# A change to a kernel

A Trainium2 kernel in raw Bass. Each change is traced through the code before it is run; then its result is given, and at the end why.

## The inputs

From the reference program:

~~~python
D_MODEL = 1024
BATCH = 1
SEQ = 1024
DEPTH = 1
DEC_BATCH = 8
DEC_SEQ = 8
PAST_LEN = 2048
PAGE_SIZE = 128
D_MIX = D_MODEL
N_HEADS_ATT = 8
HEAD_DIM_ATT = (D_MIX // 2) // N_HEADS_ATT
ATT_W = N_HEADS_ATT * HEAD_DIM_ATT
N_IDX_HEADS = 4
IDX_DIM = 64
TOP_K_MAX = 256
Q_BLOCK = 128
N_HEADS_GDN = 4
HEAD_DIM_K = 128
HEAD_DIM_V = (D_MIX - ATT_W) // N_HEADS_GDN
GDN_K = N_HEADS_GDN * HEAD_DIM_K
GDN_V = N_HEADS_GDN * HEAD_DIM_V
CONV_W = 4
CONV_CH = 2 * GDN_K + GDN_V
CHUNK = 64
D_FF = 4 * D_MODEL
EPS = 1e-6
SPLIT_SIZES = (ATT_W, ATT_W, ATT_W, N_IDX_HEADS * IDX_DIM, IDX_DIM, N_IDX_HEADS,
               CONV_CH, N_HEADS_GDN, N_HEADS_GDN, GDN_V)
N_IN = 3 * ATT_W + N_IDX_HEADS * IDX_DIM + IDX_DIM + N_IDX_HEADS + CONV_CH + 2 * N_HEADS_GDN + GDN_V
kernel_name = 'hybrid_dsa_gated_deltanet_step'
_drawn_inputs = setup_inputs
def setup_inputs(seed: int = 0) -> dict:
    key = jax.random.key(seed)
    ks = jax.random.split(key, 24)
    f32 = jnp.float32
    nrm = lambda k, shape, s: jax.random.normal(k, shape, f32) * s
    n_pages = PAST_LEN // PAGE_SIZE
    n_used = DEC_BATCH * n_pages
    n_phys = n_used + n_used // 4
    perm = jax.random.permutation(ks[0], n_phys).astype(jnp.int32)
    page_table = perm[:n_used].reshape(DEC_BATCH, n_pages)
    dt = jnp.exp(jax.random.uniform(ks[1], (DEPTH, N_HEADS_GDN), f32, math.log(1e-3), math.log(1e-1)))
    dt_bias = dt + jnp.log(-jnp.expm1(-dt))
    a_log = jnp.log(jax.random.uniform(ks[2], (DEPTH, N_HEADS_GDN), f32, 1.0, 16.0))
    return {
        'x_prompt': nrm(ks[3], (BATCH, SEQ, D_MODEL), 1.0),
        'x_sample': nrm(ks[4], (DEC_BATCH, DEC_SEQ, D_MODEL), 1.0),
        'cache_k': nrm(ks[5], (DEPTH, n_phys, PAGE_SIZE, N_HEADS_ATT, HEAD_DIM_ATT), 1.0),
        'cache_v': nrm(ks[6], (DEPTH, n_phys, PAGE_SIZE, N_HEADS_ATT, HEAD_DIM_ATT), 1.0),
        'cache_kidx': nrm(ks[7], (DEPTH, n_phys, PAGE_SIZE, IDX_DIM), 1.0),
        'state_ssm': nrm(ks[8], (DEPTH, DEC_BATCH, N_HEADS_GDN, HEAD_DIM_K, HEAD_DIM_V), HEAD_DIM_K ** -0.5),
        'state_conv': nrm(ks[9], (DEPTH, DEC_BATCH, CONV_W - 1, CONV_CH), 1.0),
        'page_table': page_table,
        'norm_mix': 1.0 + nrm(ks[10], (DEPTH, D_MODEL), 0.02),
        'w_in': nrm(ks[11], (DEPTH, D_MODEL, N_IN), D_MODEL ** -0.5),
        'conv_w': nrm(ks[12], (DEPTH, CONV_W, CONV_CH), CONV_W ** -0.5),
        'a_log': a_log,
        'dt_bias': dt_bias,
        'norm_gdn_out': 1.0 + nrm(ks[13], (DEPTH, HEAD_DIM_V), 0.02),
        'w_out': nrm(ks[14], (DEPTH, D_MIX, D_MODEL), D_MIX ** -0.5),
        'norm_mlp': 1.0 + nrm(ks[15], (DEPTH, D_MODEL), 0.02),
        'w_up': nrm(ks[16], (DEPTH, D_MODEL, D_FF), D_MODEL ** -0.5),
        'w_down': nrm(ks[17], (DEPTH, D_FF, D_MODEL), D_FF ** -0.5),
        'norm_final': 1.0 + nrm(ks[18], (D_MODEL,), 0.02),
    }
def setup_inputs(seed=0):
    import zlib
    import numpy as np
    out = dict(_drawn_inputs(seed))
    spreads = {}
    factors = {'norm_gdn_out': 6.383, 'norm_mlp': 3.308, 'norm_final': 2.903}
    for name, (base, spread) in spreads.items():
        noise = np.random.default_rng([zlib.crc32(name.encode()), seed]).standard_normal(out[name].shape)
        drawn = base * np.exp(spread * noise) if base else spread * noise
        out[name] = __import__('jax').numpy.asarray(drawn.astype(out[name].dtype))
    for name, factor in factors.items():
        out[name] = (out[name] * factor).astype(out[name].dtype)
    return out
~~~

## The kernel

This version passes the check below. Parts that the changes do not touch are left out, as marked.

~~~python
from contextlib import ExitStack
import numpy as np
import concourse.bass as bass
from concourse import mybir
F32 = mybir.dt.float32
F32R = mybir.dt.float32r
BF16 = mybir.dt.bfloat16
I32 = mybir.dt.int32
ALU = mybir.AluOpType
ACT = mybir.ActivationFunctionType
AX_X = mybir.AxisListType.X
P = 128
D = 1024
KD = D // P
SEQ = 1024
NT = SEQ // P
DB, DS = 8, 8
NS = DB * DS
TOK = SEQ + NS
# ... lines 20 to 22 left out
H, HD = 8, 64
# ... lines 24 to 26 left out
G, DK = 4, 128
GW = G * DK
CW = 4
CC = 3 * GW
CF = CC // P
FF = 4 * D
EPS = 1e-6
# ... lines 34 to 49 left out
def constants():
    r = np.arange(P)
    row, col = r[:, None], r[None, :]
# ... lines 53 to 95 left out
    at, where = 0, {}
# ... lines 97 to 106 left out
        self.at = start
    def take(self, n):
        self.at += n
        return self.at - n
LASTING = 12053
STORES = ("kidx", "mix0", "mix1", "mix2", "mix3", "conv", "ssm", "y")
class Kernel:
    def __init__(self, nc, ctx, a):
# ... lines 115 to 120 left out
        self.arena = ctx.enter_context(nc.sbuf_tensor("arena", [P, LASTING], F32))
        self.work_ctx = ExitStack()
        ctx.callback(self.work_ctx.close)
        self.work = self.work_ctx.enter_context(nc.sbuf_tensor("work", [P, self.split - LASTING], F32))
# ... lines 125 to 129 left out
        self.banks = ctx.enter_context(nc.psum_tensor("banks", [P, 8 * 512], F32))
        self.psum = [self.banks[:, i * 512:(i + 1) * 512] for i in range(8)]
# ... lines 132 to 146 left out
        self.eps = self.view(m.take(1), 1)
# ... lines 148 to 167 left out
    def view(self, at, *dims):
        n = int(np.prod(dims))
        lo, hi, of = ((0, LASTING, self.arena) if at < LASTING else (LASTING, self.split, self.work) if at < self.split
                      else (self.split, self.words, self.upper))
        assert at + n <= hi, (at, n)
        ap = of[:, at - lo:at - lo + n]
        if len(dims) == 2:
            ap = ap.rearrange("p (a b) -> p a b", a=dims[0])
        if len(dims) == 3:
            ap = ap.rearrange("p (a b c) -> p a b c", a=dims[0], b=dims[1])
        return ap
# ... lines 179 to 183 left out
    def begin_dense_part(self):
        self.work_ctx.close()
        nc, enter = self.nc, self.ctx.enter_context
        x2 = enter(nc.sbuf_tensor("x2", [P, NT, D], F32))
# ... lines 188 to 191 left out
    def sem(self, name):
        self.in_use.append(self.nc.alloc_semaphore(name=name))
        return self.in_use[-1]
# ... lines 195 to 236 left out
def stage_norm(k, tiles, load):
# ... lines 238 to 243 left out
    stat = k.view(m.take(3 * (NT + 1)), 3, NT + 1)
    loaded = k.x_loaded
    names = ("squared", "rooted", "rstd", "normed", "turned", "kept", "rounded", "rest")
    squared, rooted, scaled, normed, turned, kept, rounded, rest = (k.sem("norm_" + n) for n in names)
    n = NT + 1
    with nc.Block() as block:
        @block.gpsimd
        def _(pool):
            for t in range(n):
                r = rows_of(t)
                for half in range(2):
                    part, cols = slice(4 * half, 4 * half + 4), slice(t * P, t * P + r)
# ... lines 256 to 287 left out
        def _(dve):
# ... lines 289 to 296 left out
            def keep(t):
# ... lines 298 to 301 left out
                for half in range(2):
                    src = k.psum[2 * (t % 2) + half][:, :].rearrange("p (f n) -> p f n", f=4)[:, :, 0:r]
# ... lines 304 to 321 left out
class Threshold:
# ... lines 323 to 335 left out
        self.ready, self.tallied = {}, {}
    def place(self, i):
        rows, sc = self.scores[i]
# ... lines 339 to 342 left out
        rows, sc = self.scores[i]
# ... lines 344 to 352 left out
        rows = self.scores[tiles[0]][0]
# ... lines 354 to 358 left out
    def choose_lane(self, dve, tiles, n):
        part = slice(tiles[0], tiles[-1] + 1)
        rows = self.scores[tiles[0]][0]
# ... lines 362 to 373 left out
        self.ready[tiles[0]] = self.n_chosen
    def finish(self, dve, tiles, prefix, sem, n):
# ... lines 376 to 381 left out
        part, rows = slice(tiles[0], tiles[-1] + 1), self.scores[tiles[0]][0]
# ... lines 383 to 425 left out
def stage_mixer_projection(k):
# ... lines 427 to 451 left out
    xc = k.view(k.xc_at, CF, SEQ + CW - 1)
# ... lines 453 to 497 left out
    items = [(t, c, min(512, (t + 1) * P - c), f)
# ... lines 499 to 521 left out
    with nc.Block() as block:
# ... lines 523 to 547 left out
        def _(pool):
            def send_staged(n):
                kind, f, _, _ = tiles[n]
                pool.wait_ge(kept, kept_at[n, 2])
# ... lines 552 to 557 left out
            def add_taps(f, c):
                i = 3 * f + c
                w = c_pieces[c][1]
                for j in range(1, CW):
# ... lines 562 to 565 left out
                    pool.tensor_tensor(acc, acc, tap[(CW * i + j) % NTAP][:, 0:w], ALU.add).then_inc(added, 1)
            def low(n):
                pool.wait_ge(w_hi, n + 1)
                cols = tiles[n][3]
                pool.tensor_tensor(k.fw_lo[:, n % 2, :, 0:cols], raw[:, :, 0:cols], k.fw_hi[:, n % 2, :, 0:cols], ALU.subtract).then_inc(w_lo, 1)
            low(0)
            low(1)
            for n in range(NF + 1):
                if n and n + 1 < NF:
                    low(n + 1)
                if n == 0:
                    pool.wait_ge(kept, kept_at[0, 2])
# ... lines 578 to 599 left out
        def _(pe):
            def product(n, j):
# ... lines 602 to 606 left out
                if s >= NB:
                    pe.wait_ge(kept, kept_at[(s - NB) // 3, (s - NB) % 3])
# ... lines 609 to 612 left out
            def turn(n, j):
# ... lines 614 to 618 left out
                pe.wait_ge(kept, kept_at[n, 2])
# ... lines 620 to 624 left out
                else:
                    src = (smp[n % 2] if kind == "c" else qiT[:, f, SEQ:TOK] if kind == "qi" else stage[n % 2][0:cols, SEQ:TOK])
                    last = pe.transpose(bank[0:NS, 0:cols], src, k.c["ident"][0:cols, 0:cols])
                last.then_inc(turned, 1)
            def prompt_scores(i):
# ... lines 630 to 632 left out
                if (t, c) == (FIRST_SEL, 0):
                    pe.wait_ge(kept, kept_at[1 + f, 2])
# ... lines 635 to 640 left out
            def sample_prep():
                pe.wait_ge(p_summed, 2 * len(items))
# ... lines 643 to 715 left out
        def _(act):
# ... lines 717 to 722 left out
            def keep(n, j):
# ... lines 724 to 728 left out
                if kind == "c":
                    if j == 0:
# ... lines 731 to 737 left out
                        act.activation(xc[:, f, 0:CW - 1], k.eps.to_broadcast([P, CW - 1]), ACT.Copy, scale=0.0).then_inc(kept, 1)
                    if j < 2:
                        act.copy(xc[:, f, CW - 1 + at:CW - 1 + at + w], bank[:, 0:w]).then_inc(kept, 1)
                    else:
                        act.copy(xc[:, f, CW - 1 + at:CW - 1 + SEQ], bank[:, 0:SEQ - at]).then_inc(kept, 1)
                        act.copy(smp[n % 2], bank[:, SEQ - at:w]).then_inc(kept, 1)
                elif kind == "qi":
                    act.copy(qiT[:, f, at:at + w], bank[:, 0:w]).then_inc(kept, 1)
                else:
# ... lines 747 to 753 left out
                    act.activation(stage[n % 2][0:cols, at:at + w], bank[0:cols, 0:w], ACT.Copy,
                                   scale=HD ** -0.5 if kind == "q" else 1.0).then_inc(kept, 1)
# ... lines 756 to 785 left out
            def taps(f, c):
                i = 3 * f + c
                at, w = c_pieces[c]
                act.wait_ge(kept, kept_at[FIRST_C + f, 2])
                for j in range(CW):
# ... lines 791 to 795 left out
                    act.activation(tap[(CW * i + j) % NTAP][:, 0:w], xc[:, f, at + j:at + j + w], ACT.Copy, scale=k.conv_w[:, f, j:j + 1]).then_inc(tapped, 1)
            def silu(f, c):
# ... lines 798 to 800 left out
                act.activation(xc[:, f, at:at + w], tap[CW * i % NTAP][:, 0:w], ACT.Silu).then_inc(silued, 1)
# ... lines 802 to 827 left out
        def _(dve):
            def sum_heads(i):
                t, c, w, f = items[i]
                for par in range(2):
                    h, n = 2 * f + par, 2 * i + par
                    src, sc = k.psum[4 + 2 * (i % 2) + par][:, 0:w], k.scP[t][:, c:c + w]
                    dve.wait_ge(p_relued, n + 1)
                    if h == 0:
                        dve.tensor_scalar(sc, src, w_half[:, t, h:h + 1], None, ALU.mult).then_inc(p_summed, 1)
                    else:
                        dve.wait_ge(p_summed, n)
                        dve.scalar_tensor_tensor(out=sc, in0=src, scalar=w_half[:, t, h:h + 1], in1=sc, op0=ALU.mult, op1=ALU.add).then_inc(p_summed, 1)
                if f == 1 and c + w == (t + 1) * P:
                    own = k.scP[t][:, t * P:(t + 1) * P]
                    dve.wait_ge(p_summed, 2 * i + 2)
                    dve.tensor_tensor(own, own, k.c["score_causal"], ALU.add).then_inc(masked, 1)
# ... lines 844 to 849 left out
            def sample_lay():
# ... lines 851 to 858 left out
                for g in range(2):
                    dve.reduce_sum(w_row[:, g:g + 1], w_pick[g], AX_X).then_inc(s_prep, 1)
# ... lines 861 to 878 left out
            def own_scores():
                dve.wait_ge(s_summed, 10)
                dve.tensor_tensor(scS[0:NS, PAST:LS], k.psum[6][0:NS, 0:NS], k.c["score_new"][0:NS, :], ALU.add).then_inc(masked, 1)
# ... lines 882 to 923 left out
def stage_conv(k):
    nc, a = k.nc, k.a
    xc = k.view(k.xc_at, CF, SEQ + CW - 1)
    n_all = NT + 1
    m = Map(k.spare_at)
    k.qkvS = k.view(m.take(CF * NS), CF, NS)
    k.gates = k.view(m.take(4 * n_all * G), 4, n_all * G)
    k.small_at = m.at
    m = Map(k.free_at)
    k.lengths = L = Lengths(k)
# ... lines 934 to 946 left out
    with nc.Block() as block:
# ... lines 948 to 965 left out
        def _(pe):
            for f in range(CF):
                last = pe.transpose(k.psum[f // 4][0:CW - 1, (f % 4) * P:(f % 4 + 1) * P], xc[:, f, SEQ:SEQ + CW - 1], k.c["ident"])
            for f in range(CF):
                last = pe.transpose(k.psum[4 + f // 6][:, (f % 6) * NS:(f % 6 + 1) * NS], k.psC[0:NS, f * P:(f + 1) * P], k.c["ident"][0:NS, 0:NS])
            pe.wait_ge(landed, 16)
            n = DB * (CW - 1)
# ... lines 973 to 988 stand in the diff
            act.wait_ge(gate_s, 2)
            act.activation(w[2], w[1], ACT.Exp, scale=-1.0).then_inc(gate_s, 1)
            act.activation(w[3], ab[:, :, G:2 * G], ACT.Exp, scale=-1.0).then_inc(gate_s, 1)
# ... lines 992 to 1000 stand in the diff
        def _(dve):
            L.prepare(dve)
            dve.memset(ab, 0.0).then_inc(gate_v, 1)
            dve.wait_ge(gate_v, 1)
# ... lines 1005 to 1007 left out
            dve.tensor_tensor(w[0], ab[:, :, 0:G], k.a_row[:, G:2 * G].unsqueeze(1).to_broadcast([P, n_all, G]), ALU.add).then_inc(gate_v, 1)
# ... lines 1009 to 1012 left out
            g, beta, lnb = (k.gates[:, i, :].rearrange("p (t h) -> p t h", h=G) for i in range(3))
            dve.wait_ge(gate_s, 6)
            dve.scalar_tensor_tensor(out=w[6], in0=w[0], scalar=0.0, in1=w[4], op0=ALU.max, op1=ALU.add).then_inc(gate_v, 1)
            dve.tensor_scalar(lnb, w[5], -1.0, None, ALU.mult)
            dve.tensor_scalar(w[3], w[3], 1.0, None, ALU.add).then_inc(gate_v, 1)
            dve.wait_ge(gate_v, 6)
            dve.scalar_tensor_tensor(out=g, in0=w[6], scalar=-1.0, in1=alog.unsqueeze(1).to_broadcast([P, n_all, G]),
                                     op0=ALU.mult, op1=ALU.mult)
            dve.reciprocal(beta, w[3])
# ... lines 1022 to 1025 left out
            for j in range(CW):
                wj = k.conv_w[:, :, j:j + 1].unsqueeze(3).to_broadcast([P, CF, DB, DS])
                if j >= 2:
                    dve.wait_ge(tapped_s, n)
                dve.tensor_tensor(t4[0 if j else 1], xs4[:, :, :, j:j + DS], wj, ALU.mult).then_inc(tapped_s, 1)
                n += 1
                if j:
# ... lines 1033 to 1100 stand in the diff
                pool.tensor_tensor(zi, zi, k.gdn_row.rearrange("p h d -> p (h d)"), ALU.mult)
            pool.wait_ge(z_silu, 5)
# ... lines 1103 to 1113 stand in the diff
            act.activation(k.psZ[0:NS, :], k.psZ[0:NS, :], ACT.Silu).then_inc(z_silu, 1)
# ... lines 1115 to 1136 stand in the diff
    k.AQ = [k.view(m.take(512), G, P) for _ in range(NT + 1)]
    k.KD = [k.view(m.take(512), G, P) for _ in range(NT + 1)]
    k.temp_at = (m.take(8 * 512), k.hT_at)
    k.sq_at = m.take(512)
    assert m.at <= k.words, m.at
# ... lines 1142 to 1148 stand in the diff
    k.stat_at = m.take(3 * n)
# ... lines 1150 to 1155 stand in the diff
        @staticmethod
        def tensor(pe):
            gf = flat(g)
            pe.matmul(k.psum[0][:, 0:np_], k.c["tri"], gf[:, 0:np_], start=True, stop=True)
            pe.matmul(k.psum[0][:, np_:n], k.c["tri_s"], gf[:, np_:n], start=True, stop=True)
            pe.matmul(k.psum[1][:, 0:np_], k.c["ones"], gf[:, 0:np_], start=True, stop=True)
            pe.matmul(k.psum[1][:, np_:n], k.c["block_s"], gf[:, np_:n], start=True, stop=True)
            pe.wait_ge(base, 1)
            pe.matmul(k.psum[2][:, 0:DB * G], k.c["ones"][0:NS, :], k.gb[0:NS].rearrange("p b h -> p (b h)"), start=True, stop=True).then_inc(summed, 1)
        @staticmethod
        def vector(dve):
            dve.tensor_tensor(k.gb[0:NS], k.c["in_batch"][0:NS].unsqueeze(2).to_broadcast([NS, DB, G]),
                              g[0:NS, NT:NT + 1, :].to_broadcast([NS, DB, G]), ALU.mult).then_inc(base, 1)
            dve.wait_ge(summed, 1)
            dve.tensor_copy(flat(k.decay_sum), k.psum[0][:, 0:n]).then_inc(base, 1)
            dve.tensor_copy(flat(k.gl), k.psum[1][:, 0:n]).then_inc(base, 1)
            dve.wait_ge(base, 3)
# ... lines 1173 to 1186 stand in the diff
    return Steps
PAIRS = [(0, 1), (2, 3), (4, 5), (6, 7), (8,)]
def stage_chunks(k):
    nc = k.nc
    S = 2
# ... lines 1192 to 1198 stand in the diff
    decayed, low_made = k.sems("ch_decayed", S), k.sems("ch_low_made", S)
    levels = lambda t: LEVELS if t < NT else S_LEVELS
    steps = LEVELS
    def bank(s, i, r):
        return k.psum[4 * s + i].rearrange("p (h n) -> p h n", h=G)[0:r, :, 0:r]
    with nc.Block() as block:
        @block.tensor
        def _(pe):
            for i, pair in enumerate(PAIRS):
                for s, t in enumerate(pair):
# ... lines 1209 to 1211 left out
                    for part, b in ((1, 0), (2, 1)):
                        for h in range(G):
                            last = pe.transpose(k.psum[4 * s + b][0:r, h * P:(h + 1) * P], gdn_view(k, t, part)[:, h, :], k.c["ident"])
                    last.then_inc(turned[s], 1)
                    pe.wait_ge(spread[s], i + 1)
                    for b, mask in ((2, "low_big"), (3, "up_big")):
                        mask = k.b[mask if t < NT else mask + "_s"][0:r, 0:r].unsqueeze(1).to_broadcast([r, G, r])
                        pe.matmul(bank(s, b, r), k.c["ones"][0:r, 0:r], TG[s][0:r, :, 0:r], start=True, stop=False)
                        last = pe.matmul(bank(s, b, r), k.b["ident"][0:r, 0:r], mask, start=False, stop=True)
                    last.then_inc(decay[s], 1)
                for s, t in enumerate(pair):
                    r = rows_of(t)
                    pe.wait_ge(kept[s], i + 1)
# ... lines 1225 to 1230 left out
                for l in range(steps):
                    for s, t in enumerate(pair):
# ... lines 1233 to 1267 left out
        def _(act):
            for i, pair in enumerate(PAIRS):
                for s, t in enumerate(pair):
                    r = rows_of(t)
                    act.wait_ge(decay[s], i + 1)
                    for h in range(G):
                        act.activation(Lm[s][0:r, h, 0:r], bank(s, 2, r)[:, h, :], ACT.Exp, scale=-1.0, bias=k.gcb[0:r, t, h:h + 1])
                        last = act.activation(k.AQ[t][0:r, h, 0:r], bank(s, 3, r)[:, h, :], ACT.Exp, bias=k.ngc[0:r, t, h:h + 1])
                    last.then_inc(decayed[s], 1)
                for s, t in enumerate(pair):
# ... lines 1278 to 1283 left out
        def _(pool):
            for i, pair in enumerate(PAIRS):
                for s, t in enumerate(pair):
                    r = rows_of(t)
                    ident, low = (c[0:r, 0:r].unsqueeze(1).to_broadcast([r, G, r]) for c in (k.c["ident"], k.b["first_low"]))
# ... lines 1289 to 1293 left out
                    pool.tensor_tensor(ZM[s][0:r, G:2 * G, 0:r], TG[s][0:r, :, 0:r], ident, ALU.add).then_inc(low_made[s], 1)
        @block.vector
        def _(dve):
            for i, pair in enumerate(PAIRS):
                for s, t in enumerate(pair):
                    r = rows_of(t)
                    tri = k.c["tri" if t < NT else "tri_s"][0:r, 0:r].unsqueeze(1).to_broadcast([r, G, r])
# ... lines 1301 to 1303 left out
                    dve.tensor_tensor(TG[s][0:r, :, 0:r], tri, g[0:r, t, :].unsqueeze(2).to_broadcast([r, G, r]), ALU.mult).then_inc(spread[s], 1)
                for s, t in enumerate(pair):
                    r = rows_of(t)
                    wide = lambda x: x[0:r, t, :].unsqueeze(2).to_broadcast([r, G, P])
                    kk, vv = (k.psum[4 * s + b][0:r, :].rearrange("p (h n) -> p h n", h=G) for b in (0, 1))
                    dve.wait_ge(turned[s], i + 1)
                    if i:
# ... lines 1311 to 1317 stand in the diff
                    dve.wait_ge(decayed[s], i + 1)
                    L, A = Lm[s][0:r, :, 0:r], k.AQ[t][0:r, :, 0:r]
                    dve.tensor_tensor(L, bank(s, 0, r), L, ALU.mult)
                    dve.tensor_tensor(A, bank(s, 1, r), A, ALU.mult).then_inc(built[s], 1)
                for l in range(steps):
                    for s, t in enumerate(pair):
# ... lines 1324 to 1327 left out
                        if l == 0:
                            ident = k.c["ident"][0:r, 0:r].unsqueeze(1).to_broadcast([r, G, r])
                            up = k.b["level"][0:r, 0:r].unsqueeze(1).to_broadcast([r, G, r])
                            dve.tensor_tensor(X[s][0:r, :, 0:r], bank(s, 2, r), up, ALU.mult).then_inc(first[s], 1)
                            dve.wait_ge(first[s], i + 1)
                            dve.tensor_tensor(ZM[s][0:r, 0:G, 0:r], X[s][0:r, :, 0:r], ident, ALU.add).then_inc(grown[s], 1)
                            continue
                        mask = k.b["level"][0:r, l * P:l * P + r].unsqueeze(1).to_broadcast([r, G, r])
                        dve.tensor_tensor(X[s][0:r, :, 0:r], bank(s, 2, r), mask, ALU.mult).then_inc(masked[s], 1)
                    for s, t in enumerate(pair):
# ... lines 1338 to 1344 left out
                        dve.tensor_tensor(zm, zm, y, ALU.add).then_inc(grown[s], 1)
def stage_scan(k):
    nc, a = k.nc, k.a
    mix = k.view(k.hT_at, KD, TOK)
    z = k.view(k.z_at, NT, G, DK)
    zS = k.psZ[0:NS, :].rearrange("p (h d) -> p h d", h=G)
    m = Map(k.temp_at[0])
    S0 = k.view(m.take(DB * G * DK), DB * G, DK)
    m = Map(k.temp_at[1])
    S = [k.view(m.take(512), G, DK) for _ in range(2)]
    vnew = [k.view(m.take(512), G, DK) for _ in range(2)]
    o = [k.view(m.take(512), G, DK) for _ in range(2)]
    sq = k.view(m.take(512), G, DK)
    masked = [k.psC[:, i * DB * NS:(i + 1) * DB * NS] for i in range(3)]
    units = [(part, h) for part in (1, 0) for h in range(G)]
    assert len(units) == NT
# ... lines 1361 to 1367 stand in the diff
    mask_sem, with_state, vm_sem, kvS, addS = (k.sem("sc_" + n) for n in ("mask", "with_state", "vmask", "kvS", "addS"))
    heads = lambda b: b.rearrange("p (h n) -> p h n", h=G)
    n_all = NT + 1
    with nc.Block() as block:
# ... lines 1372 to 1380 left out
        def _(pe):
            def turn(t):
                r = rows_of(t)
                src = o[t % 2] if t < NT else oS
                pe.wait_ge(gated, t + 1)
                if t:
                    pe.wait_ge(kept, t)
                for h in range(G):
                    last = pe.transpose(k.psum[7][:, h * P:h * P + r], src[0:r, h, :], k.c["ident"][0:r, 0:r])
                last.then_inc(turned, 1)
            for t in range(NT):
# ... lines 1392 to 1402 left out
                part, h = units[t]
                pe.wait_ge(mask_sem, t + 1)
                for b in range(DB):
                    last = pe.matmul(k.psum[4 if part else 5][0:NS, h * DK:(h + 1) * DK], masked[t % 3][:, b * NS:(b + 1) * NS],
# ... lines 1407 to 1419 left out
            for h in range(G):
                last = pe.matmul(k.psum[6][0:NS, h * DK:(h + 1) * DK], k.AQ[NT][0:NS, h, 0:NS], k.uS[0:NS, h, :], start=True, stop=True)
# ... lines 1422 to 1428 left out
                          start=True, stop=True).then_inc(kvS, 1)
            turn(NT)
        @block.scalar
        def _(act):
# ... lines 1433 to 1439 stand in the diff
        def _(dve):
            def output(t, q_bank, a_bank, out, sqr, zz):
                r = rows_of(t)
                wide = lambda x: x.unsqueeze(2).to_broadcast([r, G, DK])
# ... lines 1444 to 1449 left out
                dve.tensor_tensor(out, heads(k.psum[q_bank])[0:r], wide(k.egc[0:r, t, :]), ALU.mult).then_inc(faded, 1)
                dve.wait_ge(av, t + 1)
                dve.wait_ge(faded, t + 1)
                dve.tensor_tensor(out, out, heads(k.psum[a_bank])[0:r], ALU.add).then_inc(outs, 1)
                dve.wait_ge(outs, t + 1)
                if t:
# ... lines 1456 to 1463 stand in the diff
                dve.wait_ge(normed, t + 1)
                dve.tensor_tensor(out, out, wide(stat[0:r, 2, t * G:(t + 1) * G]), ALU.mult).then_inc(gated, 1)
            cm = k.b["columns"].rearrange("p (b n) -> p b n", b=DB)
            def mask(u):
                part, h = units[u]
                if u >= 3:
                    dve.wait_ge(with_state, u - 2)
                dve.tensor_tensor(masked[u % 3].rearrange("p (b n) -> p b n", b=DB), cm,
                                  gdn_view(k, NT, part)[:, h, :].unsqueeze(1).to_broadcast([P, DB, NS]), ALU.mult).then_inc(mask_sem, 1)
            dve.memset(S[0], 0.0).then_inc(state, 1)
            mask(0)
            for t in range(NT):
                old, new = S[t % 2], S[(t + 1) % 2]
                dve.wait_ge(state, t + 1)
                dve.tensor_tensor(new, old, k.egl[:, t, :].unsqueeze(2).to_broadcast([P, G, DK]), ALU.mult).then_inc(fade, 1)
# ... lines 1479 to 1481 left out
                dve.tensor_tensor(vnew[t % 2], gdn_view(k, t, 2), heads(k.psum[0]), ALU.subtract).then_inc(vn, 1)
                dve.wait_ge(kv, t + 1)
                dve.wait_ge(fade, t + 1)
                dve.tensor_tensor(new, new, heads(k.psum[2]), ALU.add).then_inc(state, 1)
                if t + 1 < len(units):
                    mask(t + 1)
                output(t, 1, 3, o[t % 2], sq, z[:, t])
# ... lines 1489 to 1491 left out
            dve.tensor_tensor(k.uS[0:NS], k.uS[0:NS], heads(k.psum[4])[0:NS], ALU.subtract).then_inc(vn, 1)
            dve.wait_ge(vn, NT + 1)
            for h in range(G):
                last = dve.tensor_tensor(vnm[0:NS, h, :].rearrange("p (b d) -> p b d", b=DB),
                                         k.uS[0:NS, h, :].unsqueeze(1).to_broadcast([NS, DB, DK]),
                                         k.c["in_batch"][0:NS].unsqueeze(2).to_broadcast([NS, DB, DK]), ALU.mult)
# ... lines 1498 to 1501 left out
            for n in range(2 * G):
                h, half = n // 2, n % 2
                part = S0v[:, 4 * half:4 * half + 4, h, :]
                dve.wait_ge(kvS, n + 1)
                dve.tensor_tensor(part, part, eg[:, 4 * half:4 * half + 4, h].unsqueeze(2).to_broadcast([P, 4, DK]), ALU.mult).then_inc(fadeS, 1)
                dve.wait_ge(fadeS, n + 1)
                dve.tensor_tensor(part, part, k.psum[n % 4].rearrange("p (b v) -> p b v", b=4), ALU.add).then_inc(addS, 1)
KV_RING = 4
class PageStream:
# ... lines 1511 to 1520 left out
    def load(self, q, n, cache, ring, sems):
        it, c, b2 = self.units[n]
        for p in range(4):
            at = (2 * it + b2) * NPG + 4 * c + p
            page = q.value_load(self.k.table[0:1, at:at + 1], min_val=0, max_val=cache.shape[1] - 1)
            src = cache[0, bass.ds(page, 1), :, :, :].rearrange("a p h d -> p (a h d)")
            q.dma_start(ring[n % KV_RING][:, p, :], src).then_inc(sems[n % KV_RING], 16)
# ... lines 1528 to 1533 left out
def stage_prompt_attention(k):
# ... lines 1535 to 1546 left out
    wide = [k.psC[:, i * P:(i + 1) * P] for i in range(2)]
    wideT = [k.psC[:, (2 + i) * P:(3 + i) * P] for i in range(2)]
    inv = k.psC[:, 4 * P:4 * P + 2 * n_items].rearrange("p (n h) -> p n h", h=2)
    second = k.psC[:, 5 * P:6 * P].bitcast(BF16)
    mix = k.view(k.hT_at, KD, TOK)
    items = [(t, hp) for t in range(NT) for hp in range(H // 2)]
# ... lines 1553 to 1556 left out
    laid, scores, maxed, lowered, exped, inverted, widened, turned, kept_v, kept_a, made, out = (k.sem("pa_" + n) for n in names)
# ... lines 1558 to 1570 left out
    with nc.Block() as block:
# ... lines 1572 to 1588 left out
        def _(pe):
# ... lines 1590 to 1602 left out
            def turn(n):
# ... lines 1604 to 1617 left out
                pe.transpose(k.psum[bank_of(at)][:, 0:P], wide[n % 2], k.c["ident"]).then_inc(turned, 1)
# ... lines 1619 to 1668 left out
        def _(dve):
            def maxes(n):
# ... lines 1671 to 1678 left out
                for i in range(2):
                    dve.tensor_tensor_reduce(out=prob[n % 2][:, i, 0:w], in0=k.banks[:, i * 1024:i * 1024 + w], in1=mask[:, 0:w], scale=1.0,
                                             scalar=NEG_SCORE, op0=ALU.add, op1=ALU.max, accum_out=top[:, n, i:i + 1]).then_inc(maxed, 1)
                dve.wait_ge(maxed, 2 * (n + 1))
                dve.tensor_scalar(low[:, n, :], top[:, n, :], -1.0, None, ALU.mult).then_inc(lowered, 1)
            def widen(n):
                dve.wait_ge(exped, 2 * (n + 1))
                dve.reciprocal(inv[:, n, :], tot[:, n, :]).then_inc(inverted, 1)
                dve.wait_ge(inverted, n + 1)
                if n >= 2:
                    dve.wait_ge(turned, place[(n - 2, "R", 0)] + 1)
                dve.tensor_copy(wide[n % 2].rearrange("p (h d) -> p h d", h=2), inv[:, n, :].unsqueeze(2).to_broadcast([P, 2, HD])).then_inc(widened, 1)
# ... lines 1691 to 1714 left out
def stage_sample_attention(k):
    nc = k.nc
    IT = DB // 2
# ... lines 1718 to 1722 left out
    S = [k.view(m.take(LS), LS) for _ in range(2)]
# ... lines 1724 to 1728 left out
    stat = k.psC[:, 512:512 + 3 * IT].rearrange("p (a b) -> p a b", a=3)
# ... lines 1730 to 1737 left out
    with nc.Block() as block:
# ... lines 1739 to 1870 left out
        def _(act):
# ... lines 1872 to 1883 left out
            for m in range(PAIRS_ALL):
# ... lines 1885 to 1892 left out
                if c == NCH - 1:
                    act.wait_ge(maxed, it + 1)
                    act.activation(S[it % 2], S[it % 2], ACT.Exp, bias=stat[:, 0, it:it + 1], accum_out=stat[:, 1, it:it + 1]).then_inc(exped, 1)
        @block.vector
        def _(dve):
# ... lines 1898 to 1912 left out
            def lay_output(it):
                dve.wait_ge(o_turned, it + 1)
                for h in range(H):
                    lo, p = (h % 2) * HD, h // 2
                    src = k.psum[7][lo:lo + HD, p * P:(p + 1) * P].rearrange("d (b n) -> d b n", b=2)[:, :, h * DS:(h + 1) * DS]
# ... lines 1918 to 1953 left out
def stage_output_projection(k):
# ... lines 1955 to 1957 left out
    NP = 2 * GT
# ... lines 1959 to 1964 left out
    stat = k.view(m.take(3 * (NT + 1)), 3, NT + 1)
# ... lines 1966 to 1970 left out
     squared, rooted, scaled, normed, turned, kept, rounded, rest) = (k.sem("op_" + n) for n in names)
# ... lines 1972 to 1982 left out
    with (nc.sbuf_tensor("op_raw", [P, RING, D], F32) as raw, nc.sbuf_tensor("op_w_hi", [P, RING, D], F32R) as whi,
# ... lines 1984 to 2062 left out
        def _(dve):
# ... lines 2064 to 2069 left out
            def scale(t):
# ... lines 2071 to 2077 left out
            def keep(t):
# ... lines 2079 to 2082 left out
                for half in range(2):
                    part = slice(4 * half, 4 * half + 4)
                    src = k.psum[NP + half][:, :].rearrange("p (f n) -> p f n", f=4)[:, :, 0:r]
                    g = k.g_mlp[:, part].unsqueeze(2).to_broadcast([P, 4, r])
                    dve.tensor_tensor(tmp[half][:, :, 0:r], src, g, ALU.mult).then_inc(kept, 1)
                for half in range(2):
                    part, cols = slice(4 * half, 4 * half + 4), slice(t * P, t * P + r)
# ... lines 2090 to 2094 left out
            for g in range(NG + 1):
                for f in range(KD):
                    if g in (1, NG) and f == 0:
                        dve.wait_ge(x_landed, 16 if g == 1 else 32)
                    for j in range(NP if g and f == 0 else 0):
                        t, i = GT * (g - 1) + j // 2, j % 2
                        r = rows_of(t)
                        part = k.x2[t][0:r, i * 512:(i + 1) * 512]
# ... lines 2103 to 2113 left out
def stage_mlp(k):
# ... lines 2115 to 2120 left out
    up_hi, up_lo, down_hi, down_lo, upped, relued, squared, hid_hi, hid_lo, downed, added = (k.sem("ml_" + n) for n in names)
# ... lines 2122 to 2126 left out
    gain_landed, summed, rooted, inv, done = (k.sem("fn_" + n) for n in ("gain_landed", "summed", "rooted", "inv", "done"))
# ... lines 2128 to 2131 left out
    with ExitStack() as ctx:
# ... lines 2133 to 2136 left out
        stat = k.view(m.take(3 * (NT + 1)), 3, NT + 1)
# ... lines 2138 to 2243 left out
        def _(dve):
# ... lines 2245 to 2267 left out
            for kind, f in steps:
                if kind == "down":
                    coming = 2 * f + 2
                    for n in range(ND * f, ND * (f + 1)):
# ... lines 2272 to 2277 left out
                        part = x2[t][0:r, i * 512:(i + 1) * 512]
# ... lines 2279 to 2350 left out
~~~

## The check

Each version is built for the chip and then run in the instruction-level simulator with its race detector on. The run must end, and the outputs must be finite and agree with the reference within bounds. A version can fail by a data race, a semaphore race, a deadlock, NaN or inf, wrong values, a read of memory that it has not written, or a refusal by the build. The simulator fills memory that was never written with NaN and refuses most reads of bytes that still belong to an earlier tile.

## Change 1, to the kernel above

~~~diff
--- before.py
+++ after.py
@@ -973,16 +973,15 @@
             for f in range(CF):
                 last = pe.transpose(k.psum[3][:, f * n:(f + 1) * n], state[0:n, f * P:(f + 1) * P], k.c["ident"][0:n, 0:n])
             last.then_inc(turned, 1)
-            pe.wait_ge(L.zeroed, 6)
-            for n, item in enumerate(L.prompt):
-                L.sum(pe, k.psum[6], n, item, n == 0, n == len(L.prompt) - 1)
+            for n in range(len(L.prompt)):
+                L.sum(pe, n)
         @block.scalar
         def _(act):
             act.wait_ge(turned, 1)
             for i in range(3):
                 act.copy(tail[0:CW - 1, i * 512:(i + 1) * 512], k.psum[i][0:CW - 1, :]).then_inc(tails, 1)
-            for n, item in enumerate(L.prompt):
-                L.square(act, n, item)
+            for n in range(len(L.prompt)):
+                L.square(act, n)
             act.wait_ge(gate_v, 4)
             act.activation(alog, k.a_row[:, 0:G], ACT.Exp).then_inc(gate_s, 1)
             act.activation(w[1], w[0], ACT.Abs).then_inc(gate_s, 1)
@@ -992,9 +991,6 @@
             act.wait_ge(gate_s, 4)
             act.activation(w[4], w[2], ACT.Ln, bias=1.0).then_inc(gate_s, 1)
             act.activation(w[5], w[3], ACT.Ln, bias=1.0).then_inc(gate_s, 1)
-            act.wait_ge(L.summed, len(L.prompt))
-            act.wait_ge(L.zeroed, 6)
-            L.take_root(act, k.psum[6], 512)
             act.wait_ge(tapped_s, 7)
             act.activation(k.qkvS.rearrange("p f n -> p (f n)"), tap[1].rearrange("p f n -> p (f n)"), ACT.Silu)
         @block.vector
@@ -1033,68 +1029,56 @@
                     dve.wait_ge(tapped_s, n)
                     dve.tensor_tensor(tap[1], tap[1], tap[0], ALU.add).then_inc(tapped_s, 1)
                     n += 1
-            L.invert(dve, 0, 512)
 def gdn_view(k, t, part):
     if t == NT:
         return k.qkvS[:, part * G:(part + 1) * G, :]
     return k.view(k.xc_at, CF, SEQ + CW - 1)[:, part * G:(part + 1) * G, t * P:(t + 1) * P]
 class Lengths:
-    KEY_ROW = 32
     def __init__(self, k):
         xc = k.view(k.xc_at, CF, SEQ + CW - 1)
-        self.prompt = [(xc[:, f, j * 512:(j + 1) * 512], 512, (f % G) * 2 + j + (0 if f < G else self.KEY_ROW))
-                       for f in range(2 * G) for j in range(2)]
-        self.sample = [(k.qkvS[:, part * G:(part + 1) * G, :].rearrange("p f n -> p (f n)"), G * NS, 2 * G + part * self.KEY_ROW)
-                       for part in range(2)]
-        self.n_rows = 2 * G + 1
-        self.rows = self.KEY_ROW + self.n_rows
+        self.k, self.n = k, (NT + 1) * G
+        self.prompt = [(xc[:, f, j * 512:(j + 1) * 512], f, j) for f in range(2 * G) for j in range(2)]
         m = Map(k.lengths_at)
         self.sq = [k.view(m.take(512), 512) for _ in range(4)]
-        self.root = k.view(m.take(512), 512)
-        self.inv = [k.view(m.take(512), 512), k.view(m.take(G * NS), G * NS)]
-        self.pick = [k.view(m.take(2 * self.rows), 2 * self.rows) for _ in range(2)]
-        self.spread = k.view(m.take(2 * self.n_rows * P), 2 * self.n_rows, P)
-        self.eps = k.view(m.take(1), 1)
+        self.sq_s = [k.view(m.take(512), G, P) for _ in range(2)]
+        self.size, self.log_size, self.inverse, self.root = (k.view(m.take(self.n), NT + 1, G) for _ in range(4))
         assert m.at <= k.words
+        self.bank = k.psum[6]
         self.zeroed, self.squared, self.summed = k.sem("l2_zeroed"), k.sem("l2_squared"), k.sem("l2_summed")
-        self.rooted, self.inverted = k.sem("l2_rooted"), k.sem("l2_inverted")
+    def column(self, part, t, h):
+        at = part * self.n + t * G + h
+        return self.bank[:, at:at + 1]
+    def of(self, part):
+        return self.bank[:, part * self.n:(part + 1) * self.n].rearrange("p (t h) -> p t h", h=G)
     def prepare(self, dve):
         for part in range(2):
-            dve.memset(self.pick[part], 0.0).then_inc(self.zeroed, 1)
-        dve.memset(self.eps[0:self.KEY_ROW, :], EPS * DK).then_inc(self.zeroed, 1)
-        dve.memset(self.eps[self.KEY_ROW:2 * self.KEY_ROW, :], EPS).then_inc(self.zeroed, 1)
-        dve.wait_ge(self.zeroed, 2)
-        for part in range(2):
-            dve.memset(self.pick[part][:, self.rows - 1:self.rows], 1.0 if part else float(DK)).then_inc(self.zeroed, 1)
-    def square(self, act, n, item):
-        src, w, row = item
+            dve.memset(self.sq_s[part], 0.0).then_inc(self.zeroed, 1)
+    def square(self, act, n):
         if n >= 4:
             act.wait_ge(self.summed, n - 3)
-        act.activation(self.sq[n % 4][:, 0:w], src, ACT.Square).then_inc(self.squared, 1)
-    def sum(self, pe, bank, n, item, start, stop):
-        src, w, row = item
-        one = self.pick[row // self.KEY_ROW][:, self.rows - 1 - row:2 * self.rows - 1 - row]
+        act.activation(self.sq[n % 4], self.prompt[n][0], ACT.Square).then_inc(self.squared, 1)
+    def square_sample(self, act, part):
+        act.wait_ge(self.zeroed, 2)
+        act.activation(self.sq_s[part][:, :, 0:NS], self.k.qkvS[:, part * G:(part + 1) * G, :], ACT.Square).then_inc(self.squared, 1)
+    def sum(self, pe, n):
+        _, f, j = self.prompt[n]
         pe.wait_ge(self.squared, n + 1)
-        pe.matmul(bank[0:self.rows, 0:w], one, self.sq[n % 4][:, 0:w], start=start, stop=stop).then_inc(self.summed, 1)
-    def take_root(self, act, bank, w):
-        act.activation(self.root[0:self.rows, 0:w], bank[0:self.rows, 0:w], ACT.Sqrt, bias=self.eps[0:self.rows, :]).then_inc(self.rooted, 1)
-    def invert(self, dve, which, w):
-        dve.wait_ge(self.rooted, which + 1)
-        dve.reciprocal(self.inv[which][0:self.rows, 0:w], self.root[0:self.rows, 0:w]).then_inc(self.inverted, 1)
+        for i in range(4):
+            last = pe.matmul(self.column(f // G, 4 * j + i, f % G), self.sq[n % 4][:, i * P:(i + 1) * P], self.k.c["ones"][:, 0:1],
+                             start=True, stop=True)
+        last.then_inc(self.summed, 1)
+    def sum_sample(self, pe, part):
+        pe.wait_ge(self.squared, len(self.prompt) + part + 1)
+        for h in range(G):
+            last = pe.matmul(self.column(part, NT, h), self.sq_s[part][:, h, :], self.k.c["ones"][:, 0:1], start=True, stop=True)
+        last.then_inc(self.summed, 1)
 def stage_l2norm(k, gates):
     nc = k.nc
     L = k.lengths
-    ready, wide, scaled = (k.sem("l2_" + n) for n in ("ready", "wide", "scaled"))
-    items = [(0, item) for item in L.prompt] + [(1, item) for item in L.sample]
-    NPI = len(L.prompt)
     z, z_silu = k.view(k.z_at, NT * GW), k.sem("l2_z_silu")
     with nc.Block() as block:
         @block.gpsimd
         def _(pool):
-            for part in range(2):
-                at = part * L.KEY_ROW
-                pool.tensor_copy(L.spread[0:L.rows, part * L.n_rows:(part + 1) * L.n_rows, :],
-                                 k.c["ident"][0:L.rows, at:at + L.n_rows].unsqueeze(2).to_broadcast([L.rows, L.n_rows, P])).then_inc(ready, 1)
             for i in range(NT):
                 pool.wait_ge(z_silu, i // 2 + 1)
                 zi = z[:, i * GW:(i + 1) * GW]
@@ -1103,11 +1087,8 @@
             pool.tensor_tensor(k.psZ[0:NS, :], k.psZ[0:NS, :], k.gdn_row[0:NS].rearrange("p h d -> p (h d)"), ALU.mult)
         @block.scalar
         def _(act):
-            for i, item in enumerate(L.sample):
-                L.square(act, NPI + i, item)
-            act.wait_ge(L.summed, NPI + len(L.sample))
-            act.wait_ge(L.inverted, 1)
-            L.take_root(act, k.psum[3], G * NS)
+            for part in range(2):
+                L.square_sample(act, part)
             gates.scalar(act)
             for i in range(4):
                 act.activation(z[:, i * 1024:(i + 1) * 1024], z[:, i * 1024:(i + 1) * 1024], ACT.Silu).then_inc(z_silu, 1)
@@ -1115,22 +1096,11 @@
         @block.tensor
         def _(pe):
             gates.tensor(pe)
-            for i, item in enumerate(L.sample):
-                L.sum(pe, k.psum[3], NPI + i, item, i == 0, i == len(L.sample) - 1)
-            pe.wait_ge(ready, 2)
-            for n, (which, (src, w, row)) in enumerate(items):
-                if n >= 4:
-                    pe.wait_ge(scaled, n - 3)
-                pe.wait_ge(L.inverted, which + 1)
-                pe.matmul(k.psum[4 + n % 4][:, 0:w], L.spread[0:L.rows, row // L.KEY_ROW * L.n_rows + row % L.KEY_ROW, :],
-                          L.inv[which][0:L.rows, 0:w], start=True, stop=True).then_inc(wide, 1)
+            for part in range(2):
+                L.sum_sample(pe, part)
         @block.vector
         def _(dve):
             gates.vector(dve)
-            L.invert(dve, 1, G * NS)
-            for n, (which, (src, w, row)) in enumerate(items):
-                dve.wait_ge(wide, n + 1)
-                dve.tensor_tensor(src, src, k.psum[4 + n % 4][:, 0:w], ALU.mult).then_inc(scaled, 1)
             gates.vector_last(dve)
 def stage_gates(k):
     m = Map(k.free_at)
@@ -1142,7 +1112,9 @@
     m = Map(k.small_at)
     n = (NT + 1) * G
     k.uS = k.view(m.take(512), G, P)
-    k.decay_sum, k.gcb, k.ngc, k.egc, k.ebc, k.ekd, k.egl, k.gl, k.t1 = (k.view(m.take(n), NT + 1, G) for _ in range(9))
+    k.decay_sum, k.gcb, k.ngc, k.egc, k.ebc, k.ekd, k.egl, k.gl, k.t1, k.bnk, k.eps_q = (k.view(m.take(n), NT + 1, G) for _ in range(11))
+    L = k.lengths
+    all_summed = len(L.prompt) + 2
     k.gb = k.view(m.take(DB * G), DB, G)
     k.eglS = k.view(m.take(DB * G), DB * G)
     k.o_at = m.take(512)
@@ -1150,6 +1122,7 @@
     assert m.at <= k.split, m.at
     g, beta, lnb = (k.gates[:, i, :].rearrange("p (t h) -> p t h", h=G) for i in range(3))
     summed, base, diff, done = k.sem("gt_summed"), k.sem("gt_base"), k.sem("gt_diff"), k.sem("gt_exp")
+    logged, sized, inverted = k.sem("gt_logged"), k.sem("gt_sized"), k.sem("gt_inverted")
     np_ = NT * G
     flat = lambda x: x.rearrange("p t h -> p (t h)")
     class Steps:
@@ -1173,14 +1146,30 @@
             dve.tensor_tensor(flat(k.gcb), flat(k.decay_sum), flat(lnb), ALU.add).then_inc(diff, 1)
             dve.tensor_scalar(flat(k.ngc), flat(k.decay_sum), -1.0, None, ALU.mult).then_inc(diff, 1)
             dve.tensor_tensor(flat(k.t1), flat(k.gl), flat(k.decay_sum), ALU.subtract).then_inc(diff, 1)
+            dve.wait_ge(L.summed, all_summed)
+            dve.tensor_scalar(L.size, L.of(1), EPS, None, ALU.add).then_inc(sized, 1)
+            dve.tensor_scalar(k.eps_q, L.of(0), EPS, EPS * DK, ALU.add, ALU.mult)
+            dve.wait_ge(sized, 1)
+            dve.reciprocal(L.inverse, L.size).then_inc(inverted, 1)
+            dve.wait_ge(inverted, 1)
+            dve.tensor_tensor(flat(L.inverse), flat(L.inverse), flat(beta), ALU.mult).then_inc(inverted, 1)
         @staticmethod
         def vector_last(dve):
+            dve.wait_ge(logged, 2)
+            dve.wait_ge(diff, 1)
+            dve.tensor_tensor(flat(k.gcb), flat(k.gcb), flat(L.log_size), ALU.subtract)
+            dve.tensor_tensor(flat(k.bnk), flat(beta), flat(L.root), ALU.mult)
             dve.wait_ge(done, 1)
-            dve.tensor_tensor(flat(k.ebc), flat(k.egc), flat(beta), ALU.mult)
+            dve.wait_ge(inverted, 2)
+            dve.tensor_tensor(flat(k.ebc), flat(k.egc), flat(L.inverse), ALU.mult)
         @staticmethod
         def scalar(act):
+            act.wait_ge(L.summed, all_summed)
+            act.activation(L.log_size, L.of(1), ACT.Ln, bias=k.eps).then_inc(logged, 1)
             act.wait_ge(diff, 3)
             act.activation(flat(k.egc), flat(k.decay_sum), ACT.Exp).then_inc(done, 1)
+            act.wait_ge(logged, 1)
+            act.activation(L.root, L.log_size, ACT.Exp, scale=-0.5).then_inc(logged, 1)
             act.activation(flat(k.egl), flat(k.gl), ACT.Exp)
             act.activation(flat(k.ekd), flat(k.t1), ACT.Exp)
             act.activation(k.eglS, k.psum[2][:, 0:DB * G], ACT.Exp)
@@ -1192,7 +1181,6 @@
     t_at = [Map(at) for at in k.temp_at]
     kbe, vb, Lm, X, TG = ([k.view(m.take(512), G, P) for m in t_at] for _ in range(5))
     ZM = [k.view(m.take(1024), 2 * G, P) for m in t_at]
-    beta = k.gates[:, 1, :].rearrange("p (t h) -> p t h", h=G)
     g = k.gates[:, 0, :].rearrange("p (t h) -> p t h", h=G)
     names = ("spread", "turned", "decay", "kept", "gram", "built", "first", "x_made", "masked", "y_made", "grown", "solved", "left")
     (spread, turned, decay, kept, gram, built, first, x_made, masked, y_made, grown, solved, left) = (k.sems("ch_" + n, S) for n in names)
@@ -1311,7 +1299,7 @@
                         dve.wait_ge(solved[s], i)
                     dve.tensor_tensor(kbe[s][0:r], kk, wide(k.ebc), ALU.mult)
                     dve.tensor_tensor(k.KD[t][0:r], kk, wide(k.ekd), ALU.mult)
-                    dve.tensor_tensor(vb[s][0:r], vv, wide(beta), ALU.mult).then_inc(kept[s], 1)
+                    dve.tensor_tensor(vb[s][0:r], vv, wide(k.bnk), ALU.mult).then_inc(kept[s], 1)
                 for s, t in enumerate(pair):
                     r = rows_of(t)
                     dve.wait_ge(gram[s], i + 1)
@@ -1361,7 +1349,7 @@
     vnm = k.view(k.temp_at[1], G, DB * DK)
     oS, sqS = k.view(k.o_at, G, DK), k.view(k.sq_at, G, DK)
     stat = k.view(k.stat_at, 3, (NT + 1) * G)
-    fade, fadeS = k.sem("sc_fade"), k.sem("sc_fadeS")
+    fade, fadeS, summed = k.sem("sc_fade"), k.sem("sc_fadeS"), k.sem("sc_summed")
     names = ("ws", "qs", "vnew", "av", "kv", "state", "scaled", "out", "sq", "sum", "root", "inv", "norm", "gated", "turned", "kept")
     (ws, qs, vn, av, kv, state, faded, outs, sqd, sm, root, inv, normed, gated, turned, kept) = (k.sem("sc_" + n) for n in names)
     landed, out_sem = k.sem("sc_landed"), k.stored["ssm"]
@@ -1433,7 +1421,7 @@
             for t in range(n_all):
                 r = rows_of(t)
                 act.wait_ge(sm, t + 1)
-                act.activation(stat[0:r, 1, t * G:(t + 1) * G], stat[0:r, 0, t * G:(t + 1) * G], ACT.Sqrt, scale=1.0 / DK, bias=k.eps[0:r, :]).then_inc(root, 1)
+                act.activation(stat[0:r, 1, t * G:(t + 1) * G], stat[0:r, 0, t * G:(t + 1) * G], ACT.Sqrt).then_inc(root, 1)
                 act.wait_ge(turned, t + 1)
                 act.copy(mix[:, KD // 2:KD, t * P:t * P + r], heads(k.psum[7])[:, :, 0:r]).then_inc(kept, 1)
         @block.vector
@@ -1456,8 +1444,11 @@
                     dve.wait_ge(sm, t)
                 dve.tensor_tensor(sqr, out, out, ALU.mult).then_inc(sqd, 1)
                 dve.wait_ge(sqd, t + 1)
-                dve.reduce_sum(stat[0:r, 0, t * G:(t + 1) * G], sqr, AX_X).then_inc(sm, 1)
+                dve.reduce_sum(stat[0:r, 0, t * G:(t + 1) * G], sqr, AX_X).then_inc(summed, 1)
                 dve.tensor_tensor(out, out, zz, ALU.mult).then_inc(normed, 1)
+                dve.wait_ge(summed, t + 1)
+                dve.scalar_tensor_tensor(out=stat[0:r, 0, t * G:(t + 1) * G], in0=stat[0:r, 0, t * G:(t + 1) * G], scalar=1.0 / DK,
+                                         in1=k.eps_q[0:r, t, :], op0=ALU.mult, op1=ALU.add).then_inc(sm, 1)
                 dve.wait_ge(root, t + 1)
                 dve.reciprocal(stat[0:r, 2, t * G:(t + 1) * G], stat[0:r, 1, t * G:(t + 1) * G]).then_inc(inv, 1)
                 dve.wait_ge(inv, t + 1)
~~~

### Trace

1. Hunks in order.
 - Conv PE, ACT and DVE: `L.sum` and `L.square` lose their items, and `wait_ge(L.zeroed, 6)`, `take_root` and DVE's `invert` go. Bank 6, `squared` and `summed` are touched.
 - `Lengths`: row-picking gives way to per-token columns in `psum[6]`. `sq_s`, `size`, `log_size` and `inverse` are new, and `root` is redefined.
 - `stage_l2norm`: `spread`, `wide` and `scaled` are removed, so q and k stay unnormalised. The sample squares and sums are added.
 - `stage_gates`: `bnk`, `eps_q`, and semaphores `logged`, `sized`, `inverted`. `gcb` and `ebc` change.
 - `stage_chunks`: `vb` uses `k.bnk`.
 - `stage_scan`: `Sqrt` drops its bias and scale, and a DVE instruction adds `eps_q` under `sc_summed`.

2. Columns and shapes. `self.n` = 9*4 = 36. Item n=0 is f=0, j=0: part 0, h 0, t 0..3, columns 0, 4, 8, 12. Item 7 is f=3, j=1: t 4..7, h 3, columns 19, 23, 27, 31. Item 15 is f=7, j=1: part 1, columns 55, 59, 63, 67. Samples take 32..35 and 68..71. All 72 columns are written once, inside one 512-column bank. Each matmul has stationary `sq[n % 4][:, i*P:(i+1)*P]`, 128 by 128, and moving `ones[:, 0:1]`, giving [128,1] with tokens on partitions, which matches `t`. Both operands are fp32 in SBUF and the output is in PSUM.

3. Does each `start=True` in bank 6 destroy earlier columns? The Trainium skill's PSUM page says `first_mm` clears bits and leaves data. Every column is complete after one matmul, so nothing has to accumulate afterwards. The sums survive.

4. Does bank 6 survive until the next block? Printed conv transposes go to banks 0..2 (`f // 4`), to 4 and 5 (`4 + f // 6`), and to 3. `gates.tensor` writes 0, 1 and 2. The spreading matmuls that used 4..7 are deleted. No printed instruction overwrites bank 6 before its readers.

5. Ring of squares. n=4 waits `summed` 1, so matmul group 0 has read slot 0. n=15 waits 12, covering item 11 in slot 3. The PE waits `squared` n+1. `last.then_inc` sits on the fourth matmul, and matmuls complete in program order, so it covers all four.

6. Samples. `prepare` does two memsets, `zeroed` = 2, and `square_sample` waits for 2. It then writes columns 0..63 of each head. The PE reads 128 columns, of which 64..127 are the memset zeros. No NaN enters. `squared` reaches 17 and 18, and the PE waits 17 and 18. `summed` ends at 16+2 = 18 = `all_summed`. The removed `zeroed` 6 has no remaining waiter.

7. Can the block deadlock? ACT squares both samples before its first wait on `summed`. The PE needs `base` 1 from DVE's first instruction, then issues its group with `summed` of the gates, then the samples. DVE reaches `wait_ge(L.summed, 18)` only after the three `diff` increments. ACT needs `diff` 3 and `logged` 1, both already produced. `vector_last` needs `logged` 2, `done` 1 and `inverted` 2; none depends on a later DVE instruction. Pool waits on `z_silu` only up to 5, with four loop increments plus the sample one. No cycle.

8. DVE dependencies. `size` to reciprocal: `sized` 1. Reciprocal to multiply: `inverted` 1. Multiply to `ebc`: `inverted` 2. `gcb` in place: `diff` 1 is its own writer, as first increment of that queue, and `logged` 2 covers both `log_size` and `root`. `egc` is covered by `done` 1. On ACT, `root` reads `log_size` after `logged` 1. `bnk` and `eps_q` are read only in later blocks.

9. PSUM reads of bank 6. DVE issues `tensor_scalar(L.size, L.of(1), ...)` and `tensor_scalar(k.eps_q, L.of(0), ...)` after `summed` 18. ACT issues `activation(L.log_size, L.of(1), ACT.Ln, ...)` after the same value. Nothing orders ACT against DVE, and the two can read the same bank and quadrants together. The PSUM page says that read against read on a bank and quadrant also raises a collision on the chip. The check here is a simulator with a race detector; two reads have no conflicting bytes, and neither can change what the other gets there. Whether it counts read pairs of a bank is not shown. The suspicion stays open.

10. Algebra for keys. With r² = sum of k² + EPS, define ũ = u/r. Then ũ_i = (beta/r)v − (beta/r²)·egc·k_i S − Σ(beta/r²)·decay·(k_i·k_j)ũ_j. The code has `bnk` = beta·exp(−0.5 ln r²) on v. `ebc` = egc·beta/r² multiplies `kk`. `gcb` − ln r² is the bias of `Lm`. `KD` with raw k times ũ equals the normalised key times u, so the state is right. The output's `AQ` with raw k times ũ is consistent too.

11. Algebra for queries. The old inverse was 1/sqrt(DK(ss+EPS)), so the new o is larger by sqrt(DK(ss+EPS)). The norm then needs mean(o²) + EPS·DK(ss+EPS). `eps_q` is (ss+EPS)·(EPS·DK) and the added instruction forms sum/DK + `eps_q`. The unbiased root matches. `k.eps` for `Ln` is [P,1]; its fill is not printed, but it was the scan's root bias.

12. Padding rows of the sample tile. ss = 0 gives ln(1e-6), root 1000, inverse 1e6, all finite. Consumers slice `[0:r]` with r = 64.

13. Scan semaphores. `reduce_sum` raises `summed` to t+1, DVE waits t+1, and writes stat in place with `sm` t+1, which ACT awaits. For t=0 and t=8 the counts are 1 and 9. At t≥1 `wait_ge(sm, t)` still follows the reduction of t−1, so `sqr` is free. `sc_summed` differs from `sc_sum`. The operands are SBUF, equal shape [r, 4].

14. Space. `Lengths` takes 2048 + 1024 + 144 = 3216 words, less than the old total near 5797. The small map grows by 72 words under `assert m.at <= k.split`; `k.split` is left out, so the total cannot be formed. Removed `beta` in `stage_chunks` has no printed use left.

15. Weighing. Counts, columns, the rescaling and the added waits all agree. The riskiest new access is the double read of bank 6 by ACT and DVE; its data is closed against the PE by `wait_ge(L.summed, all_summed)` on both queues, but not between the readers. If the detector counts reading pairs, a bank conflict would come first; the unseen space margin ranks behind it. The forecast is a pass with that reservation.

Verdict before the run: it passes the check (chance of passing: 66 in 100).

### Result

The version failed with a data race.

~~~text
PsumBankConflict: PSUM bank conflict (core 0): Activation READ(banks) and the earlier DVE READ(banks) both use PSUM bank 6, partitions 0-31, and nothing orders them: the earlier instruction is DVE instruction #621 and engine Activation is only synchronized with DVE instructions through #614.
Prior Instruction I-8029 : DVE TensorScalarPtr out=[dt.float32@work_set+18888:[[19643, 128], [1, 36]]] in=[dt.float32@banks_set+3072:[[4096, 128], [1, 36]], 0.000001, 0.000128] op0=AluOpType.add reverse0=False op1=AluOpType.mult reverse1=False apply_transpose=False is_tensor_scalar_addr=False is_scalar_tensor_tensor=False is_tensor_tensor_scan=False negate_second_output=False 
Current Instruction I-7986 : ACT Activation wait:S[l2_summed]>=18 out=[dt.float32@upper_set+18812:[[21504, 128], [1, 36]]] in=[dt.float32@banks_set+3108:[[4096, 128], [1, 36]], dt.float32@arena_set+3348:[[12053, 128], [1, 1]], 1, 0] func=ActivationFunctionType.Ln  update:S[gt_logged]++1
~~~

## Trying a fix

Step 9 found it: Activation's `ACT.Ln` read of `L.of(1)` and DVE #621, the `k.eps_q` read of `L.of(0)`, share bank 6, partitions 0-31, while Activation is synchronized only through #614. `L.size` already holds `L.of(1)` plus `EPS` in SBUF, so Activation needs no bank read.

~~~diff
--- before.py
+++ after.py
@@ -1165,6 +1165,6 @@
         @staticmethod
         def scalar(act):
-            act.wait_ge(L.summed, all_summed)
-            act.activation(L.log_size, L.of(1), ACT.Ln, bias=k.eps).then_inc(logged, 1)
+            act.wait_ge(sized, 1)
+            act.activation(L.log_size, L.size, ACT.Ln).then_inc(logged, 1)
             act.wait_ge(diff, 3)
             act.activation(flat(k.egc), flat(k.decay_sum), ACT.Exp).then_inc(done, 1)
~~~

Both reads of bank 6 now sit on DVE, and `sized` 1 orders the write of `L.size` before the logarithm. DVE reaches that increment without anything ACT produces after its sample squares, so no cycle forms. The counts of `logged` and `sized` stay 1 per producer, and no space is added. The value is the same sum. What remains is a second fault hidden behind the first, in the scan's new instruction or in accuracy with unnormalised keys. Chance of passing: 84 in 100.

The patched version passed the check.

The run confirms that taking the logarithm from `L.size` removes the conflict, and that no second fault follows in this check; the patched version was not run on a chip. The patch cures the fault and keeps the change's scheme whole. It gives up one overlap: ACT's `Ln` now starts only after DVE has written `L.size`. That the value stays the same rests on the left-out fill of `k.eps`, likely `EPS`.

## Why change 1 failed

The Trainium skill's PSUM page gives the rule: a ScalarE read with a VectorE read on one bank and quadrant raises `PSUM_COLLISION`, at disjoint columns too, and mostly returns wrong data, so a chip is harmed if the two overlap. The checker counts such a pair as well. Before the change ACT's `take_root` was the reader of the sums, and DVE's `invert` read `self.root` in SBUF after `rooted`.

The trace in hindsight. Step 9 found the exact pair, quoted the page's rule that read against read collides, then weakened it with "two reads have no conflicting bytes" and left it open. Step 15 turned that into a pass "with that reservation", ranking an established violation below clean algebra. The check's list does not say whether a bank conflict between two reads counts; that it does is shown by the message. For the chip the page and the two identical `L.summed` waits were enough.

Step 8 is loose: it calls `diff` 1 the "first increment of that queue". DVE raises `base` and other semaphores earlier; it is the first increment of `diff`, which does cover the `gcb` write.

The counts in steps 2, 5 and 6 recompute correctly: 72 columns, `squared` 18, `summed` 18. Step 14's old total also holds: 2048 + 512 + 512 + 256 + 164 + 2304 + 1 = 5797 words. The patched version passed with the rescaling of steps 10 and 11 and the scan semaphores of step 13 unchanged.

To carry over. When a change lets ScalarE and VectorE both read results in one PSUM bank, look for an order between those two engines, not only between each and TensorE; on one bank and quadrant, read against read at disjoint columns is already a conflict.
